# A change to a kernel

A Trainium2 kernel in Tile for eight cores. Each change is traced through the code before it is run; then its result is given, and at the end why.

## The inputs

From the reference program:

~~~python
D_MODEL = 1024
BATCH = 1
SEQ = 1024
DEPTH = 1
MEM_LEN = 256
EPS = 1e-6
SB_HEADS = 16
SB_HEAD_DIM = 64
SB_WIDTH = SB_HEADS * SB_HEAD_DIM
SB_BLOCK = 128
SSD_EXPAND = 2
SSD_INNER = SSD_EXPAND * D_MODEL
SSD_HEAD_DIM = 64
SSD_HEADS = SSD_INNER // SSD_HEAD_DIM
SSD_GROUPS = 4
SSD_HEADS_PER_GROUP = SSD_HEADS // SSD_GROUPS
SSD_STATE = 128
SSD_CONV = 4
SSD_CHUNK = 128
SSD_CONV_DIM = SSD_INNER + 2 * SSD_GROUPS * SSD_STATE
MEM_HEADS = 4
MEM_HEAD_DIM = 256
MEM_WIDTH = MEM_HEADS * MEM_HEAD_DIM
N_BRANCHES = 3
D_FF = 4 * D_MODEL
IN_SIZES = (3 * SB_WIDTH, SSD_INNER, SSD_CONV_DIM, SSD_HEADS, MEM_WIDTH, N_BRANCHES * D_MODEL)
D_IN_PROJ = int(sum(IN_SIZES))
SPLIT_POINTS = tuple(int(v) for v in np.cumsum(IN_SIZES)[:-1])
kernel_name = "hybrid_gated_stickbreak_ssd_memxattn_block"
_drawn_inputs = setup_float32
def setup_float32(seed: int = 0) -> dict:
    key = jax.random.key(0)
    ks = jax.random.split(key, 24)
    nrm = jax.random.normal
    f32 = jnp.float32
    def gain(k, n):
        return 1.0 + 0.05 * nrm(k, (DEPTH, n), f32)
    dt0 = jnp.exp(jax.random.uniform(ks[6], (DEPTH, SSD_HEADS), f32, minval=np.log(1e-3), maxval=np.log(1e-1)))
    dt_bias = dt0 + jnp.log(-jnp.expm1(-dt0))
    return {
        "x": nrm(ks[0], (BATCH, SEQ, D_MODEL), f32),
        "mem": nrm(ks[1], (BATCH, MEM_LEN, D_MODEL), f32),
        "norm_mix_pre": gain(ks[2], D_MODEL),
        "w_in": nrm(ks[3], (DEPTH, D_MODEL, D_IN_PROJ), f32) * D_MODEL ** -0.5,
        "conv_w": nrm(ks[4], (DEPTH, SSD_CONV, SSD_CONV_DIM), f32) * SSD_CONV ** -0.5,
        "conv_b": 0.02 * nrm(ks[5], (DEPTH, SSD_CONV_DIM), f32),
        "dt_bias": dt_bias,
        "a_log": jnp.log(jax.random.uniform(ks[7], (DEPTH, SSD_HEADS), f32, minval=1.0, maxval=16.0)),
        "d_skip": 1.0 + 0.1 * nrm(ks[8], (DEPTH, SSD_HEADS), f32),
        "ssd_norm": gain(ks[9], SSD_INNER),
        "norm_mem": gain(ks[10], D_MODEL),
        "w_mem_kv": nrm(ks[11], (DEPTH, D_MODEL, 2 * MEM_WIDTH), f32) * D_MODEL ** -0.5,
        "w_sb_out": nrm(ks[12], (DEPTH, SB_WIDTH, D_MODEL), f32) * SB_WIDTH ** -0.5,
        "w_ssd_out": nrm(ks[13], (DEPTH, SSD_INNER, D_MODEL), f32) * SSD_INNER ** -0.5,
        "w_mem_out": nrm(ks[14], (DEPTH, MEM_WIDTH, D_MODEL), f32) * MEM_WIDTH ** -0.5,
        "w_o": nrm(ks[15], (DEPTH, D_MODEL, D_MODEL), f32) * D_MODEL ** -0.5,
        "norm_mix_post": gain(ks[16], D_MODEL),
        "norm_mlp_pre": gain(ks[17], D_MODEL),
        "w_up": nrm(ks[18], (DEPTH, D_MODEL, D_FF), f32) * D_MODEL ** -0.5,
        "w_down": nrm(ks[19], (DEPTH, D_FF, D_MODEL), f32) * D_FF ** -0.5,
        "norm_mlp_post": gain(ks[20], D_MODEL),
    }
def setup_float32(seed=0):
    import zlib
    import numpy as np
    out = dict(_drawn_inputs(seed))
    spreads = {}
    factors = {'conv_b': 16.615, 'norm_mem': 8.0, 'd_skip': 7.632, 'ssd_norm': 8.0}
    for name, (base, spread) in spreads.items():
        noise = np.random.default_rng([zlib.crc32(name.encode()), seed]).standard_normal(out[name].shape)
        drawn = base * np.exp(spread * noise) if base else spread * noise
        out[name] = __import__('jax').numpy.asarray(drawn.astype(out[name].dtype))
    for name, factor in factors.items():
        out[name] = (out[name] * factor).astype(out[name].dtype)
    return out
def setup_inputs():
    return {k: jnp.asarray(v).astype(jnp.bfloat16) for k, v in setup_float32(0).items()}
~~~

## The kernel

This version passes the check below.

~~~python
import contextlib
import concourse.bass as bass
from concourse import mybir
BF = mybir.dt.bfloat16
F32 = mybir.dt.float32
AF = mybir.ActivationFunctionType
OP = mybir.AluOpType
AX = mybir.AxisListType
EPS = 1e-6
ALL = [list(range(8))]
def input_shard_spec():
    return {}
def kernel(tc, ins, outs):
    nc = tc.nc
    out = outs[0]
    x = ins["x"][0]
    w_in = ins["w_in"][0].rearrange("(k p) c -> p k c", p=128)
    w_kv = ins["w_mem_kv"][0].rearrange("(k p) c -> p k c", p=128)
    w_sb = ins["w_sb_out"][0].rearrange("(k p) c -> p k c", p=128)
    w_ssd = ins["w_ssd_out"][0].rearrange("(k p) c -> p k c", p=128)
    w_mo = ins["w_mem_out"][0].rearrange("(k p) c -> p k c", p=128)
    w_o = ins["w_o"][0].rearrange("(k p) c -> p k c", p=128)
    w_up = ins["w_up"][0].rearrange("(k p) c -> p k c", p=128)
    w_down = ins["w_down"][0].rearrange("(k p) c -> p k c", p=128)
    pid = nc.sync.partition_id()
    gid = pid // 2
    V, S, G, T = nc.vector, nc.scalar, nc.gpsimd, nc.tensor
    def mm(o, lhsT, rhs, start, stop):
        return T.matmul(o, lhsT, rhs, start=start, stop=stop, skip_group_check=True)
    with tc.sbuf_pool(name="cst", bufs=1) as cst, tc.sbuf_pool(name="act", bufs=1) as act, tc.sbuf_pool(name="tmp", bufs=2) as tmp, \
            tc.sbuf_pool(name="wbig", bufs=8) as wbig, tc.psum_pool(name="ps", bufs=3) as psp, tc.psum_pool(name="pz", bufs=4) as pzp, \
            tc.psum_pool(name="pa", bufs=1) as pap, nc.allow_low_precision(reason="bf16 activations"), \
            nc.allow_non_contiguous_dma(reason="slices"), contextlib.ExitStack() as est:
        def bank(dt=F32, pool=None):
            if pool is None:
                if mode[0] == 2:
                    mode[1] += 1
                    pool = pzp if mode[1] % 7 % 2 else psp
                else:
                    pool = (psp, pzp)[mode[0]]
            return pool.tile([128, 512] if dt == F32 else [128, 1024], dt, tag="b", name="b" + stg[0])
        mode = [2, 0]
        stg = ["0"]
        s2tag = dict(mem0="A", pr="A", mem1="B", prT="B", qT="C", cbm="C", mgb="C", kT="D", kTb="N", bt="D", mgT="D", h1b="E",
                     ysb="F", u2="F", carry0="G", sbr="G", carry1="H", fo="H", carry2="L", carry3="M", ymT="I", qa="J", qr="K")
        def s2(name, shape=(128, 1024), dt=BF):
            return act.tile(list(shape), dt, name=name, tag=s2tag[name])
        def wslot(cols, name):
            return wbig.tile([128, 8, cols], BF, name=name, tag="w")
        def wload(w, c0, cols, off, src=None):
            return nc.sync.dma_start(out=w[:, :, c0:c0 + cols], in_=(src if src is not None else w_in)[:, :, bass.ds(off, cols)])
        prow = cst.tile([40, 128], BF, name="prow")
        nc.scalar.dma_start(out=prow[0:8, :], in_=ins["norm_mix_pre"][0].rearrange("(r c) -> r c", c=128))
        nc.scalar.dma_start(out=prow[8:16, :], in_=ins["norm_mem"][0].rearrange("(r c) -> r c", c=128))
        nc.scalar.dma_start(out=prow[16:24, :], in_=ins["norm_mlp_pre"][0].rearrange("(r c) -> r c", c=128))
        nc.scalar.dma_start(out=prow[24:40, :], in_=ins["ssd_norm"][0].rearrange("(r c) -> r c", c=128))
        xh = {}
        def xload(h):
            xh[h] = wbig.tile([128, 4, 1024], BF, name=f"xh{h}", tag="w")
            for t in range(4):
                nc.sync.dma_start(out=xh[h][:, t, :], in_=x[(4 * h + t) * 128:(4 * h + t + 1) * 128, :])
        xload(1)
        wqk = wslot(384, "wqk")
        wload(wqk, 128, 128, 1024 + pid * 128)
        wload(wqk, 0, 128, pid * 128)
        xload(0)
        wv = wslot(388, "wvdz")
        wload(wv, 0, 128, 2048 + pid * 128)
        wload(wv, 128, 4, 8192 + pid * 4)
        wq, wk, wmq = wqk[:, :, 0:128], wqk[:, :, 128:256], wqk[:, :, 256:384]
        dtb = cst.tile([128, 4], BF, name="dtb")
        nc.sync.dma_start(out=dtb[:], in_=ins["dt_bias"][0, bass.ds(pid * 4, 4)].partition_broadcast(128))
        alg = cst.tile([128, 4], BF, name="alg")
        nc.sync.dma_start(out=alg[:], in_=ins["a_log"][0, bass.ds(pid * 4, 4)].partition_broadcast(128))
        me = []
        for t in range(2):
            mi = s2(f"mem{t}")
            nc.sync.dma_start(out=mi[:], in_=ins["mem"][0, t * 128:(t + 1) * 128, :])
            me.append(mi)
        wkk = wslot(256, "wkk")
        wload(wkk, 0, 128, pid * 128, w_kv)
        wload(wkk, 128, 128, 1024 + pid * 128, w_kv)
        wload(wqk, 256, 128, 8224 + pid * 128)
        wx = wslot(512, "wx")
        wload(wx, 0, 256, 5120 + pid * 256)
        wload(wx, 256, 128, 7168 + gid * 128)
        wload(wx, 384, 128, 7680 + gid * 128)
        crow = cst.tile([20, 128], BF, name="crow")
        cw = ins["conv_w"][0]
        cb = ins["conv_b"]
        for i, off in enumerate((pid * 256, pid * 256 + 128, 2048 + gid * 128, 2560 + gid * 128)):
            nc.sync.dma_start(out=crow[4 * i:4 * i + 4, :], in_=cw[:, bass.ds(off, 128)])
            nc.sync.dma_start(out=crow[16 + i:17 + i, :], in_=cb[:, bass.ds(off, 128)])
        wload(wv, 132, 256, 3072 + pid * 256)
        wg = wslot(384, "wg")
        wload(wg, 0, 384, 9248 + pid * 384)
        dsk = cst.tile([128, 4], BF, name="dsk")
        nc.sync.dma_start(out=dsk[:], in_=ins["d_skip"][0, bass.ds(pid * 4, 4)].partition_broadcast(128))
        xo = act.tile([128, 1024], BF, name="xo")
        nc.sync.dma_start(out=xo[:], in_=x[bass.ds(pid * 128, 128), :])
        gpost = cst.tile([128, 1024], BF, name="gpost")
        gmlp = cst.tile([128, 1024], BF, name="gmlp")
        nc.sync.dma_start(out=gpost[:], in_=ins["norm_mix_post"][0].partition_broadcast(128))
        nc.sync.dma_start(out=gmlp[:], in_=ins["norm_mlp_post"][0].partition_broadcast(128))
        def a2a(dst, src):
            with tc.collective(replica_groups=ALL, shared_outs=[dst], sems=1) as cc:
                cc.remote_dma_broadcast_einops(dst, src, remote_sem=cc.sems[0], rearrange="R p S f -> S p R f")
                cc.wait_inc(cc.sems[0], 16, acquire=[dst])
        chunks = {}
        def big(key, src, shape, tag=None):
            w = act.tile(shape, BF, name="wchunk_" + tag, tag=tag) if tag else wbig.tile(shape, BF, name="wchunk", tag="w")
            nc.sync.dma_start(out=w[:], in_=src)
            chunks[key] = w
        ident = cst.tile([128, 128], BF, name="ident")
        V.memset(ident[:], 1.0)
        tri = cst.tile([128, 128], BF, name="tri")
        V.memset(tri[:], 1.0)
        tril = cst.tile([128, 128], BF, name="tril")
        V.memset(tril[:], 1.0)
        ones = cst.tile([128, 128], BF, name="ones")
        V.memset(ones[:], 1.0)
        umat = cst.tile([128, 128], BF, name="umat")
        V.memset(umat[:], 1.0)
        G.affine_select(out=ident[:], in_=ident[:], compare_op=OP.is_equal, fill=0.0, base=0,
                        pattern=[[-1, 128]], channel_multiplier=1)
        G.affine_select(out=tri[:], in_=tri[:], compare_op=OP.is_ge, fill=0.0, base=0,
                        pattern=[[1, 128]], channel_multiplier=-1)
        G.affine_select(out=tril[:], in_=tril[:], compare_op=OP.is_gt, fill=0.0, base=0,
                        pattern=[[1, 128]], channel_multiplier=-1)
        G.affine_select(out=umat[:], in_=umat[:], compare_op=OP.is_gt, fill=0.0, base=0,
                        pattern=[[-1, 128]], channel_multiplier=1)
        nones = cst.tile([128, 128], BF, name="nones")
        V.memset(nones[:], -1.0)
        ntri = cst.tile([128, 128], BF, name="ntri")
        V.tensor_scalar(ntri[:], tril[:], 1.0, None, op0=OP.subtract)
        nmask = cst.tile([128, 128], BF, name="nmask")
        V.tensor_scalar(nmask[:], tril[:], 1.0, 1e30, op0=OP.subtract, op1=OP.mult)
        nhalf = cst.tile([128, 16], F32, name="nhalf")
        V.memset(nhalf[:], -0.5)
        epsc = cst.tile([128, 1], F32, name="epsc")
        V.memset(epsc[:], EPS)
        prm = cst.tile([128, 64], F32, name="prm")
        pp = bank(BF)
        T.transpose(pp[:, 0:40], prow[:], ident[0:40, 0:40])
        V.tensor_copy(prm[:, 0:40], pp[:, 0:40])
        g_mix, g_mem, g_mlp, g_ssd = prm[:, 0:8], prm[:, 8:16], prm[:, 16:24], prm[:, 24:40]
        exps, silus = [], []
        def switch(name, before):
            pre = S.preload_act_table_set(name)
            for i in before:
                tc.add_manual_dep(pre.ins, i.ins.name, mybir.DependencyInfo(
                    mybir.DependencyClass.NoSync, mybir.DependencyReason.DATA), reason="table set")
            est.enter_context(tc.issue_after(pre.ins))
        switch("natural_log_exp_and_others", [])
        stg[0] = "nrm"
        def rstd_pool(ms, n, nm):
            r = tmp.tile([128, n], F32, name="rs_" + nm, tag="rs_" + nm)
            G.tensor_scalar(r[:], ms, EPS, None, op0=OP.add)
            G.tensor_tensor(r[:], r[:], nhalf[:, 0:n], op=OP.pow)
            return r
        def norm_T(src, dst, gain, i):
            junk = tmp.tile([128, 1024], BF, name="junk", tag="junk", bufs=1)
            ms = tmp.tile([128, 1], F32, name="ms", tag="ms")
            S.activation(junk[:], src[:], AF.Square, scale=1.0 / 32.0, accum_out=ms[:])
            r = rstd_pool(ms[:], 1, "n")
            un = tmp.tile([128, 1024], BF, name="un", tag="un")
            V.tensor_scalar(un[:], src[:], r[:], None, op0=OP.mult)
            p = bank(BF)
            for k in range(8):
                T.transpose(p[:, k * 128:(k + 1) * 128], un[:, k * 128:(k + 1) * 128], ident[:])
            V.tensor_tensor(dst, p[:].rearrange("p (k t) -> p k t", k=8),
                            gain.unsqueeze(2).to_broadcast([128, 8, 128]), op=OP.mult)
        uTh = [act.tile([128, 8, 512], BF, name=f"uT{i}", tag=f"uT{i}") for i in range(2)]
        def uTs(k, t0, nt):
            o = t0 % 4 * 128
            return uTh[t0 // 4][:, k, o:o + nt * 128]
        def in_norm(h, pool):
            xs = xh[h]
            ms = tmp.tile([128, 4], F32, name="ms4_", tag="ms4_")
            for t in range(4):
                if t % 2:
                    j_ = tmp.tile([128, 1024], BF, name="jkb", tag="un")
                    V.scalar_tensor_tensor(j_[:], xs[:, t, :], 1.0 / 1024, xs[:, t, :], op0=OP.mult, op1=OP.mult,
                                           accum_out=ms[:, t:t + 1])
                else:
                    j_ = tmp.tile([128, 1024], BF, name="jka", tag="junk", bufs=1)
                    S.activation(j_[:], xs[:, t, :], AF.Square, scale=1.0 / 32.0, accum_out=ms[:, t:t + 1])
            S.activation(ms[:], ms[:], AF.Ln, bias=epsc[:])
            S.activation(ms[:], ms[:], AF.Exp, scale=-0.5)
            for t in range(4):
                V.tensor_scalar(xs[:, t, :], xs[:, t, :], ms[:, t:t + 1], None, op0=OP.mult)
            for k2 in range(4):
                p = bank(BF, pool)
                for t in range(4):
                    for kk in range(2):
                        k = 2 * k2 + kk
                        T.transpose(p[:, kk * 512 + t * 128:kk * 512 + (t + 1) * 128], xs[:, t, k * 128:(k + 1) * 128], ident[:])
                for kk in range(2):
                    k = 2 * k2 + kk
                    if kk:
                        V.tensor_scalar(uTh[h][:, k, :], p[:, kk * 512:kk * 512 + 512], g_mix[:, k:k + 1], None, op0=OP.mult)
                    else:
                        S.activation(uTh[h][:, k, :], p[:, kk * 512:kk * 512 + 512], AF.Copy, scale=g_mix[:, k:k + 1])
        qT = s2("qT")
        kT = [s2("kT"), s2("kTb")]
        vt = act.tile([128, 2, 8, 128], BF, name="vt", tag="vt")
        for i in range(2):
            G.memset(kT[i][64 - 64 * i:128 - 64 * i, :], 0.0)
            G.memset(vt[:, i, :, 64 - 64 * i:128 - 64 * i], 0.0)
        dtr = act.tile([128, 8, 4], F32, name="dtr")
        def proj_qkv(h):
            stg[0] = "qk"
            for w in (wk, wq):
                p = bank()
                for k in range(8):
                    mm(p[:], w[:, k, :], uTs(k, h * 4, 4), k == 0, k == 7)
                hs = slice(h * 512, (h + 1) * 512)
                with tc.high_priority():
                    if w is wk:
                        V.tensor_copy(kT[0][0:64, hs], p[0:64, :])
                        S.activation(kT[1][64:128, hs], p[64:128, :], AF.Copy)
                    else:
                        V.tensor_scalar(qT[:, hs], p[:], 0.125, None, op0=OP.mult)
            stg[0] = "vdt"
            for t in range(4 * h + 3, 4 * h - 1, -1):
                p = bank()
                for k in range(8):
                    mm(p[:, 0:132], uTs(k, t, 1), wv[:, k, 0:132], k == 0, k == 7)
                with tc.high_priority():
                    V.tensor_copy(vt[:, 0, t, 0:64], p[:, 0:64])
                    S.activation(vt[:, 1, t, 64:128], p[:, 64:128], AF.Copy)
                with tc.high_priority():
                    V.tensor_tensor(dtr[:, t, :], p[:, 128:132], dtb[:], op=OP.add)
        mode[0] = 0
        in_norm(1, pzp)
        proj_qkv(1)
        stg[0] = "sb"
        ysb = s2("ysb", (128, 8, 128))
        carry = [s2(f"carry{i}") for i in range(4)]
        for c in carry:
            G.memset(c[:], 0.0)
        yacc = [pap.tile([128, 512], F32, name=f"yacc{0}", tag="ya")]
        for ch in (1, 0):
            ya = yacc[0] if ch == 1 else pap.tile([128, 512], F32, name="yacc1", tag="ya")
            first = [True, True]
            for kb in range(4 * ch + 3, -1, -1):
                if ch == 1 and kb == 3:
                    stg[0] = "nrm"
                    with tc.high_priority():
                        in_norm(0, psp)
                        proj_qkv(0)
                    stg[0] = "sb"
                q0 = max(kb * 128, ch * 512)
                n = (ch + 1) * 512 - q0
                o = q0 - ch * 512
                diag = kb >= 4 * ch
                for i in range(2):
                    z = pzp.tile([128, 512], F32, tag="b", name="zb")
                    mm(z[:, 0:n], kT[i][:, kb * 128:(kb + 1) * 128], qT[:, q0:q0 + n], True, not diag)
                    if diag:
                        mm(z[:, 0:128], ident[:], nmask[:], False, True)
                    e = tmp.tile([128, 512], BF, name="e", tag="e", bufs=4)
                    S.activation(e[:, 0:n], z[:, 0:n], AF.Exp)
                    V.tensor_scalar(e[:, 0:n], e[:, 0:n], 2.0 ** 50, None, op0=OP.min)
                    ll = e
                    S.activation(ll[:, 0:n], e[:, 0:n], AF.Ln, bias=1.0)
                    V.tensor_tensor(ll[:, 0:n], z[:, 0:n], ll[:, 0:n], op=OP.max)
                    last = kb == 4 * ch + 3
                    nc_ = n - 128 if diag else n
                    mm(z[:, 0:n], ntri[:], ll[:, 0:n], False, nc_ == 0)
                    c, cn = carry[i + 2 * (kb % 2)], carry[i + 2 * ((kb + 1) % 2)]
                    if nc_ > 0:
                        mm(z[:, n - nc_:n], nones[:], c[:, q0 + n - nc_:q0 + n], False, True)
                    if kb > 0:
                        V.tensor_tensor(cn[:, q0:q0 + n], c[:, q0:q0 + n], ll[:, 0:n], op=OP.add)
                    wt = tmp.tile([128, 512], BF, name="wt", tag="wt", bufs=4)
                    exps.append(S.activation(wt[:, 0:n], z[:, 0:n], AF.Exp))
                    mm(ya[:, o:512], vt[:, i, kb, :], wt[:, 0:n], first[0], kb == 0 and i == 1)
                    first[0] = False
            V.tensor_copy(ysb[:, 4 * ch:4 * ch + 4, :], ya[:].rearrange("p (c t) -> p c t", c=4))
        stg[0] = "ssdt"
        dt = act.tile([128, 32], F32, name="dt")
        da = act.tile([128, 32], BF, name="da")
        dtf = dtr[:].rearrange("p c h -> p (c h)")
        de = tmp.tile([128, 32], F32, name="de")
        with tc.high_priority():
            S.activation(de[:], dtf, AF.Exp)
            V.tensor_scalar(de[:], de[:], 2.0 ** 50, None, op0=OP.min)
            S.activation(dt[:], de[:], AF.Ln, bias=1.0)
            V.tensor_tensor(dt[:], dt[:], dtf, op=OP.max)
            na = cst.tile([128, 4], F32, name="na")
            S.activation(na[:], alg[:], AF.Exp)
            V.tensor_scalar(na[:], na[:], -1.0, None, op0=OP.mult)
            V.tensor_tensor(da[:].rearrange("p (c h) -> p c h", c=8), dt[:].rearrange("p (c h) -> p c h", c=8),
                            na[:].unsqueeze(1).to_broadcast([128, 8, 4]), op=OP.mult)
        p = bank()
        mm(p[:, 0:32], tri[:], da[:], True, False)
        mm(p[:, 32:64], umat[:], da[:], False, False)
        mm(p[:, 64:96], ones[:], da[:], False, True)
        ex = act.tile([128, 3, 8, 4], F32, name="ex")
        with tc.high_priority():
            S.activation(ex[:].rearrange("p a c h -> p (a c h)"), p[:, 0:96], AF.Exp)
        stg[0] = "memq"
        qa = s2("qa", (128, 8, 128))
        for h in (0, 1):
            p = bank()
            for k in range(8):
                mm(p[:], wmq[:, k, :], uTs(k, h * 4, 4), k == 0, k == 7)
            with tc.high_priority():
                V.tensor_scalar(qa[:, h * 4:h * 4 + 4, :], p[:].rearrange("p (a b) -> p a b", a=4), 1.0 / 16, None,
                                op0=OP.mult)
        qr = s2("qr", (128, 8, 128))
        a2a(qr[:], qa[:])
        pp = bank(BF)
        T.transpose(pp[:, 0:20], crow[:], ident[0:20, 0:20])
        with tc.high_priority():
            V.tensor_copy(prm[:, 40:60], pp[:, 0:20])
        dg = cst.tile([128, 16, 128], BF, name="dg")
        with tc.high_priority():
            for i in range(16):
                G.tensor_scalar(dg[:, i, :], ident[:], prm[:, 40 + i:41 + i], None, op0=OP.mult)
        stg[0] = "kv"
        mT = act.tile([128, 8, 256], BF, name="mT", tag="mT")
        for t in range(2):
            with tc.high_priority():
                norm_T(me[t], mT[:, :, t * 128:(t + 1) * 128], g_mem, t)
        kvm = act.tile([128, 512], BF, name="kvm")
        p = bank()
        for k in range(8):
            mm(p[:, 0:256], wkk[:, k, 0:128], mT[:, k, :], k == 0, False)
        for t in range(2):
            for k in range(8):
                mm(p[:, 256 + t * 128:384 + t * 128], mT[:, k, t * 128:(t + 1) * 128], wkk[:, k, 128:256], False,
                   k == 7)
        with tc.high_priority():
            V.tensor_copy(kvm[:], p[:])
        kva = act.tile([128, 8, 512], BF, name="kva", tag="xc")
        with tc.collective(replica_groups=ALL, shared_outs=[kva[:]], sems=1) as cc:
            inc = cc.remote_dma_broadcast_einops(kva[:], kvm[:], remote_sem=cc.sems[0], repeat="R p f -> S p R f")
            cc.wait_inc(cc.sems[0], 16, acquire=[kva[:]])
        stg[0] = "xbc"
        xr = act.tile([128, 4, 1027], BF, name="xr", tag="xr")
        V.memset(xr[:, :, 0:3], 0.0)
        xc = act.tile([128, 4, 1024], BF, name="xc", tag="xc")
        dec = act.tile([128, 8, 4, 128], BF, name="dec", tag="dec")
        def seg(c):
            dtri = tmp.tile([128, 4, 128], BF, name="dtri", tag="dtri")
            with tc.high_priority():
                G.tensor_tensor(dtri[:], tri[:].unsqueeze(1).to_broadcast([128, 4, 128]),
                                da[:, 4 * c:4 * c + 4].unsqueeze(2).to_broadcast([128, 4, 128]), op=OP.mult)
            p = bank()
            mm(p[:], umat[:], dtri[:].rearrange("p a b -> p (a b)"), True, True)
            with tc.high_priority():
                exps.append(S.activation(dec[:, c, :, :].rearrange("p a b -> p (a b)"), p[:], AF.Exp))
        def mem_attn():
            stg[0] = "memattn"
            pr = s2("pr", (128, 4, 256))
            nmx = tmp.tile([128, 4], F32, name="nmx")
            sm = tmp.tile([128, 4], F32, name="sm")
            for h2 in range(2):
                p = bank()
                for hh in range(2):
                    h = 2 * h2 + hh
                    for j in range(2):
                        mm(p[:, hh * 256:(hh + 1) * 256], qr[:, 2 * h + j, :], kva[:, 2 * h + j, 0:256],
                           hh == 0 and j == 0, j == 1)
                V.tensor_reduce(nmx[:, 2 * h2:2 * h2 + 2], p[:].rearrange("p (a b) -> p a b", a=2), axis=AX.X, op=OP.max)
                V.tensor_scalar(nmx[:, 2 * h2:2 * h2 + 2], nmx[:, 2 * h2:2 * h2 + 2], -1.0, None, op0=OP.mult)
                for hh in range(2):
                    h = 2 * h2 + hh
                    exps.append(S.activation(pr[:, h, :], p[:, hh * 256:(hh + 1) * 256], AF.Exp, bias=nmx[:, h:h + 1],
                                             accum_out=sm[:, h:h + 1]))
            V.reciprocal(sm[:], sm[:])
            V.tensor_tensor(pr[:], pr[:], sm[:].unsqueeze(2).to_broadcast([128, 4, 256]), op=OP.mult)
            prT = s2("prT", (128, 8, 128))
            p = bank(BF)
            for h in range(4):
                for j in range(2):
                    T.transpose(p[:, (2 * h + j) * 128:(2 * h + j + 1) * 128], pr[:, h, j * 128:(j + 1) * 128], ident[:])
            V.tensor_copy(prT[:].rearrange("p a b -> p (a b)"), p[:])
            ymT = s2("ymT", (128, 8, 128))
            for h2 in range(2):
                p = bank()
                for q in range(4):
                    s = h2 * 4 + q
                    h = s // 2
                    for j in range(2):
                        mm(p[:, q * 128:(q + 1) * 128], kva[:, s, 256 + j * 128:384 + j * 128], prT[:, 2 * h + j, :],
                           q == 0 and j == 0, j == 1)
                V.tensor_copy(ymT[:, h2 * 4:h2 * 4 + 4, :], p[:].rearrange("p (a b) -> p a b", a=4))
            return ymT
        wl = [wx[:, :, j * 128:(j + 1) * 128] for j in range(4)]
        for h in range(2):
            if h == 1:
                ymT = mem_attn()
            for j in range(4):
                stg[0] = "xbc"
                p = bank()
                for k in range(8):
                    mm(p[:], wl[j][:, k, :], uTs(k, h * 4, 4), k == 0, k == 7)
                with tc.high_priority():
                    V.tensor_copy(xr[:, j, 3 + h * 512:3 + (h + 1) * 512], p[:])
                seg(h * 4 + j)
        sbr = s2("sbr", (128, 8, 128))
        a2a(sbr[:], ysb[:])
        switch("silu_and_others", exps)
        stg[0] = "conv"
        for h in range(2):
            for j in (2, 3, 0, 1):
                p = bank()
                for w in range(4):
                    mm(p[:], dg[:, j * 4 + w, :], xr[:, j, w + h * 512:w + h * 512 + 512], w == 0, w == 3)
                silus.append(
                    S.activation(xc[:, j, h * 512:(h + 1) * 512], p[:], AF.Silu, bias=prm[:, 56 + j:57 + j]))
        stg[0] = "ssd"
        mode[0] = 1
        cbm = s2("cbm", (128, 8, 128))
        for c2 in range(2):
            p = bank()
            for cc in range(4):
                c = c2 * 4 + cc
                mm(p[:, cc * 128:(cc + 1) * 128], xc[:, 2, c * 128:(c + 1) * 128],
                   xc[:, 3, c * 128:(c + 1) * 128], cc == 0, cc == 3)
            V.tensor_tensor(cbm[:, c2 * 4:c2 * 4 + 4, :], p[:].rearrange("p (a b) -> p a b", a=4),
                            tri[:].unsqueeze(1).to_broadcast([128, 4, 128]), op=OP.mult)
        dcol = cst.tile([128, 2], F32, name="dcol")
        dsv = dsk[:].rearrange("p (t i) -> p t i", t=2)
        V.tensor_copy(dcol[0:64, :], dsv[0:64, :, 0])
        V.tensor_copy(dcol[64:128, :], dsv[64:128, :, 1])
        ddg = cst.tile([128, 2, 128], BF, name="ddg")
        for i in range(2):
            V.tensor_scalar(ddg[:, i, :], ident[:], dcol[:, i:i + 1], None, op0=OP.mult)
        xdt = act.tile([128, 8, 256], BF, name="xdt", tag="xdt")
        xe = act.tile([128, 8, 256], BF, name="xe", tag="xe")
        bt = s2("bt", (128, 8, 128))
        for c2 in range(4):
            p = bank(BF)
            for cc in range(2):
                for j in range(3):
                    c = 2 * c2 + cc
                    T.transpose(p[:, cc * 384 + j * 128: cc * 384 + (j + 1) * 128],
                                xc[:, j, c * 128:(c + 1) * 128], ident[:])
            for cc in range(2):
                c = 2 * c2 + cc
                V.tensor_tensor(xdt[:, c, :].rearrange("p (h d) -> p h d", h=4),
                                p[:, cc * 384:cc * 384 + 256].rearrange("p (h d) -> p h d", h=4),
                                dt[:, 4 * c:4 * c + 4].unsqueeze(2).to_broadcast([128, 4, 64]), op=OP.mult)
                G.tensor_tensor(xe[:, c, :].rearrange("p (h d) -> p h d", h=4),
                                xdt[:, c, :].rearrange("p (h d) -> p h d", h=4),
                                ex[:, 1, c, :].unsqueeze(2).to_broadcast([128, 4, 64]), op=OP.mult)
            S.activation(bt[:, 2 * c2:2 * c2 + 2, :],
                         p[:, 0:768].rearrange("p (c a) -> p c a", c=2)[:, :, 256:384], AF.Copy)
        hst = act.tile([128, 256], F32, name="hst")
        V.memset(hst[:], 0.0)
        hy = act.tile([128, 2, 8, 256], BF, name="hy", tag="xr")
        hb, yg = hy[:, 0, :, :], hy[:, 1, :, :]
        for c in range(7):
            p = bank()
            mm(p[:, 0:256], bt[:, c, :], xe[:, c, :], True, True)
            V.tensor_tensor(hst[:].rearrange("p (h d) -> p h d", h=4), hst[:].rearrange("p (h d) -> p h d", h=4),
                            ex[:, 2, c, :].unsqueeze(2).to_broadcast([128, 4, 64]), op=OP.mult)
            V.tensor_tensor(hst[:], hst[:], p[:, 0:256], op=OP.add)
            G.tensor_copy(hb[:, c + 1, :], hst[:])
        for c in range(8):
            V.tensor_tensor(dec[:, c, :, :], dec[:, c, :, :], cbm[:, c, :].unsqueeze(1).to_broadcast([128, 4, 128]), op=OP.mult)
            p = bank()
            for i in range(2):
                mm(p[:, i * 128:(i + 1) * 128], xc[:, i, c * 128:(c + 1) * 128], ddg[:, i, :], i == 0, False)
            for h in range(4):
                mm(p[:, h * 64:(h + 1) * 64], dec[:, c, h, :], xdt[:, c, h * 64:(h + 1) * 64], False, False)
            if c > 0:
                mm(p[:, 256:512], xc[:, 3, c * 128:(c + 1) * 128], hb[:, c, :], False, True)
                yt = tmp.tile([128, 256], F32, name="yt", tag="yt")
                V.tensor_tensor(yt[:].rearrange("p (h d) -> p h d", h=4),
                                p[:, 256:512].rearrange("p (h d) -> p h d", h=4),
                                ex[:, 0, c, :].unsqueeze(2).to_broadcast([128, 4, 64]), op=OP.mult)
                V.tensor_tensor(yg[:, c, :], yt[:], p[:, 0:256], op=OP.add)
            else:
                V.tensor_copy(yg[:, c, :], p[:, 0:256])
        stg[0] = "z"
        mode[0] = 0
        zs = act.tile([128, 8, 256], BF, name="zs")
        for t in range(8):
            p = bank()
            for k in range(8):
                mm(p[:, 0:256], uTs(k, t, 1), wv[:, k, 132:388], k == 0, k == 7)
            silus.append(S.activation(zs[:, t, :], p[:, 0:256], AF.Silu))
            G.tensor_tensor(yg[:, t, :], yg[:, t, :], zs[:, t, :], op=OP.mult)
        ssr = act.tile([128, 8, 256], BF, name="ssr")
        a2a(ssr[:], yg)
        stg[0] = "gate"
        ga = act.tile([128, 8, 384], BF, name="ga", tag="ga")
        gr = act.tile([128, 8, 384], BF, name="gr")
        for t in range(8):
            p = bank()
            for k in range(8):
                mm(p[:, 0:384], uTs(k, t, 1), wg[:, k, :], k == 0, k == 7)
            silus.append(S.activation(ga[:, t, :], p[:, 0:384], AF.Tanh, scale=0.5))
            G.tensor_scalar(ga[:, t, :], ga[:, t, :], 0.5, 0.5, op0=OP.mult, op1=OP.add)
        a2a(gr[:], ga[:])
        switch("natural_log_exp_and_others", silus)
        mode[0] = 2
        stg[0] = "outp"
        gc = gr[:].rearrange("p a b -> p (a b)")
        def gate(b, h):
            return gc[:, b * 1024 + h * 512:b * 1024 + h * 512 + 512]
        mg = act.tile([128, 1024], F32, name="mg", tag="xe")
        mgb = s2("mgb", (128, 1024))
        for h in range(2):
            big(("sb", h), w_sb[:, :, h * 512:(h + 1) * 512], [128, 8, 512])
        for h in range(2):
            big(("mo", h), w_mo[:, :, h * 512:(h + 1) * 512], [128, 8, 512])
        for h in range(2):
            for kk in range(2):
                big(("sd", h, kk), w_ssd[:, kk * 8:kk * 8 + 8, h * 512:(h + 1) * 512], [128, 8, 512])
        for bi, key, src in ((0, "sb", sbr), (2, "mo", ymT)):
            for h in range(2):
                hs = slice(h * 512, (h + 1) * 512)
                p = bank()
                for k in range(8):
                    mm(p[:], src[:, k, :], chunks[(key, h)][:, k, :], k == 0, k == 7)
                if bi == 0:
                    V.tensor_tensor(mg[:, hs], p[:], gate(bi, h), op=OP.mult)
                else:
                    tt = tmp.tile([128, 512], F32, name="tt", tag="tt")
                    V.tensor_tensor(tt[:], p[:], gate(bi, h), op=OP.mult)
                    G.tensor_tensor(mg[:, hs], mg[:, hs], tt[:], op=OP.add)
        stg[0] = "ssdn"
        sst = act.tile([128, 16, 128], BF, name="sst", tag="xdt")
        msg = tmp.tile([128, 4], F32, name="msg")
        junk = tmp.tile([128, 1024], BF, name="junk", tag="junk", bufs=1)
        for g in range(4):
            S.activation(junk[:, 0:512], ssr[:, 2 * g:2 * g + 2, :].rearrange("p a b -> p (a b)"), AF.Square,
                         scale=512.0 ** -0.5, accum_out=msg[:, g:g + 1])
        rg = rstd_pool(msg[:], 4, "g")
        for g in range(4):
            V.tensor_scalar(ssr[:, 2 * g:2 * g + 2, :], ssr[:, 2 * g:2 * g + 2, :], rg[:, g:g + 1], None, op0=OP.mult)
        for h in range(2):
            p = bank(BF)
            for j in range(8):
                s = h * 4 + j // 2
                T.transpose(p[:, j * 128:(j + 1) * 128], ssr[:, s, (j % 2) * 128:(j % 2 + 1) * 128], ident[:])
            V.tensor_tensor(sst[:, h * 8:h * 8 + 8, :], p[:].rearrange("p (a b) -> p a b", a=8),
                            g_ssd[:, h * 8:h * 8 + 8].unsqueeze(2).to_broadcast([128, 8, 128]), op=OP.mult)
        stg[0] = "outp"
        for h in range(2):
            hs = slice(h * 512, (h + 1) * 512)
            p = bank()
            for k in range(16):
                mm(p[:], sst[:, k, :], chunks[("sd", h, k // 8)][:, k % 8, :], k == 0, k == 15)
            tt = tmp.tile([128, 512], F32, name="tt", tag="tt")
            V.tensor_tensor(tt[:], p[:], gate(1, h), op=OP.mult)
            V.tensor_tensor(mgb[:, hs], mg[:, hs], tt[:], op=OP.add)
        def transp4(src, dst, gain, h):
            p = bank(BF)
            for k in range(4):
                T.transpose(p[:, k * 128:(k + 1) * 128], src[:, (4 * h + k) * 128:(4 * h + k + 1) * 128], ident[:])
            pv = p[:, 0:512].rearrange("p (a b) -> p a b", a=4)
            if gain is None:
                S.activation(dst[:, 4 * h:4 * h + 4, :], pv, AF.Copy)
            else:
                V.tensor_tensor(dst[:, 4 * h:4 * h + 4, :], pv,
                                gain[:, 4 * h:4 * h + 4].unsqueeze(2).to_broadcast([128, 4, 128]), op=OP.mult)
        def rstd_act(ms, scale, nm):
            r = tmp.tile([128, 1], F32, name="ra_" + nm)
            S.activation(r[:], ms, AF.Ln, scale=scale, bias=epsc[:])
            S.activation(r[:], r[:], AF.Exp, scale=-0.5)
            return r
        stg[0] = "wo"
        mgT = s2("mgT", (128, 8, 128))
        for h in range(2):
            transp4(mgb, mgT, None, h)
        for h in range(2):
            big(("o", h), w_o[:, :, h * 512:(h + 1) * 512], [128, 8, 512], f"uT{h}")
        ms2 = tmp.tile([128, 2], F32, name="ms2")
        po = []
        po = [bank(), bank()]
        mg2 = act.tile([128, 1024], F32, name="mg2", tag="xe")
        for kh in range(2):
            for h in range(2):
                for k in range(4 * kh, 4 * kh + 4):
                    mm(po[h][:], mgT[:, k, :], chunks[("o", h)][:, k, :], k == 0, k == 7)
        for h in range(2):
            hs = slice(h * 512, (h + 1) * 512)
            jk = tmp.tile([128, 512], BF, name="jk", tag="e", bufs=4)
            S.activation(jk[:], po[h][:], AF.Square, scale=1.0 / 32, accum_out=ms2[:, h:h + 1])
            V.tensor_tensor(mg2[:, hs], po[h][:], gpost[:, hs], op=OP.mult)
        V.tensor_tensor(ms2[:, 0:1], ms2[:, 0:1], ms2[:, 1:2], op=OP.add)
        rm = rstd_act(ms2[:, 0:1], 1.0, "m")
        h1 = act.tile([128, 1024], F32, name="h1", tag="mT")
        h1b = s2("h1b", (128, 1024))
        u2 = s2("u2", (128, 8, 128))
        for h in range(2):
            hs = slice(h * 512, (h + 1) * 512)
            V.scalar_tensor_tensor(h1b[:, hs], mg2[:, hs], rm[:], xo[:, hs], op0=OP.mult, op1=OP.add)
            transp4(h1b, u2, g_mlp, h)
        for h in range(2):
            hs = slice(h * 512, (h + 1) * 512)
            G.tensor_scalar(h1[:, hs], mg2[:, hs], rm[:], None, op0=OP.mult)
            G.tensor_tensor(h1[:, hs], h1[:, hs], xo[:, hs], op=OP.add)
        stg[0] = "ffn"
        ms3 = tmp.tile([128, 1], F32, name="ms3")
        junk2 = tmp.tile([128, 1024], BF, name="junk2", tag="junk", bufs=1)
        S.activation(junk2[:], h1[:], AF.Square, scale=1.0 / 32, accum_out=ms3[:])
        c2_ = tmp.tile([128, 1], F32, name="c2_")
        V.tensor_scalar(c2_[:], ms3[:], EPS, None, op0=OP.add)
        V.reciprocal(c2_[:], c2_[:])
        c4_ = tmp.tile([128, 1], F32, name="c4_")
        V.tensor_tensor(c4_[:], c2_[:], c2_[:], op=OP.mult)
        ht = act.tile([128, 32, 128], BF, name="ht", tag="xc")
        for j in range(8):
            big(("up", j), w_up[:, :, j * 512:(j + 1) * 512], [128, 8, 512], {0: "dec"}.get(j))
        for j in range(8):
            big(("dn", j), w_down[:, j * 4:j * 4 + 4, :], [128, 4, 1024])
        for j in range(8):
            w = chunks[("up", j)]
            p = bank()
            for q in range(4):
                for k in range(8):
                    mm(p[:, q * 128:(q + 1) * 128], w[:, k, q * 128:(q + 1) * 128], u2[:, k, :],
                       q == 0 and k == 0, k == 7)
            rl = tmp.tile([128, 512], F32, name="rl", tag="tt")
            S.activation(rl[:], p[:], AF.Relu)
            V.tensor_tensor(ht[:, j * 4:j * 4 + 4, :].rearrange("p a b -> p (a b)"), rl[:], rl[:], op=OP.mult)
        pd = [bank(), bank()]
        for j in range(8):
            w = chunks[("dn", j)]
            for h, q in ([(h, q) for h in range(2) for q in range(4)] if j == 7 else [(h, q) for q in range(4) for h in range(2)]):
                k = j * 4 + q
                if True:
                    mm(pd[h][:], ht[:, k, :], w[:, q, h * 512:(h + 1) * 512], k == 0, k == 31)
        ms4 = tmp.tile([128, 2], F32, name="ms4")
        for h in range(2):
            jk = tmp.tile([128, 1024], BF, name="jk", tag="junk", bufs=1)
            S.activation(jk[:, 0:512], pd[h][:], AF.Square, scale=1.0 / 32, accum_out=ms4[:, h:h + 1])
        V.tensor_tensor(ms4[:, 0:1], ms4[:, 0:1], ms4[:, 1:2], op=OP.add)
        rf = rstd_act(ms4[:, 0:1], c4_[:], "f")
        V.tensor_tensor(rf[:], rf[:], c2_[:], op=OP.mult)
        fo = s2("fo", (128, 2, 512))
        foa = [act.tile([128, 8, 512], BF, name=f"foa{i}", tag=f"uT{i}") for i in range(2)]
        with tc.collective(replica_groups=ALL, shared_outs=[t[:] for t in foa], sems=2) as cc:
            for h in range(2):
                hs = slice(h * 512, (h + 1) * 512)
                tt = tmp.tile([128, 512], F32, name="tt", tag="tt")
                V.scalar_tensor_tensor(tt[:], pd[h][:], rf[:], gmlp[:, hs], op0=OP.mult, op1=OP.mult)
                V.tensor_tensor(fo[:, h, :], tt[:], h1[:, hs], op=OP.add)
                cc.remote_dma_broadcast_einops(foa[h][:], fo[:, h, :], remote_sem=cc.sems[h], repeat="R p f -> S p R f")
            for h in range(2):
                cc.wait_inc(cc.sems[h], 16, acquire=[foa[h][:]])
        ov = out[0].rearrange("(r p) c -> p r c", p=128)
        for h in range(2):
            for q in range(2):
                (nc.sync if q else nc.scalar).dma_start(out=ov[:, 4 * q:4 * q + 4, h * 512:(h + 1) * 512],
                                                        in_=foa[h][:, 4 * q:4 * q + 4, :])
~~~

## The check

Each version is built for the chip and then run in the instruction-level simulator with its race detector on. The run must end, and the outputs must be finite and agree with the reference within bounds. A version can fail by a data race, a semaphore race, a deadlock, NaN or inf, wrong values, a read of memory that it has not written, or a refusal by the build. The simulator fills memory that was never written with NaN and refuses most reads of bytes that still belong to an earlier tile. Tile gives a tile its slot at its first write; tiles of one tag take their slots in the order in which the code first writes them, while other ready work may be reordered; a deadlock over slots is found when the kernel is built.

## Change 1, to the kernel above

~~~diff
--- before.py
+++ after.py
@@ -317,7 +317,7 @@
             V.tensor_copy(prm[:, 40:60], pp[:, 0:20])
         dg = cst.tile([128, 16, 128], BF, name="dg")
         with tc.high_priority():
-            for i in range(16):
+            for i in range(8, 16):
                 G.tensor_scalar(dg[:, i, :], ident[:], prm[:, 40 + i:41 + i], None, op0=OP.mult)
         stg[0] = "kv"
         mT = act.tile([128, 8, 256], BF, name="mT", tag="mT")
@@ -352,6 +352,7 @@
             mm(p[:], umat[:], dtri[:].rearrange("p a b -> p (a b)"), True, True)
             with tc.high_priority():
                 exps.append(S.activation(dec[:, c, :, :].rearrange("p a b -> p (a b)"), p[:], AF.Exp))
+        yms = [None]
         def mem_attn():
             stg[0] = "memattn"
             pr = s2("pr", (128, 4, 256))
@@ -372,13 +373,17 @@
                                              accum_out=sm[:, h:h + 1]))
             V.reciprocal(sm[:], sm[:])
             V.tensor_tensor(pr[:], pr[:], sm[:].unsqueeze(2).to_broadcast([128, 4, 256]), op=OP.mult)
+            yield
+            stg[0] = "memattn"
             prT = s2("prT", (128, 8, 128))
             p = bank(BF)
             for h in range(4):
                 for j in range(2):
                     T.transpose(p[:, (2 * h + j) * 128:(2 * h + j + 1) * 128], pr[:, h, j * 128:(j + 1) * 128], ident[:])
             V.tensor_copy(prT[:].rearrange("p a b -> p (a b)"), p[:])
-            ymT = s2("ymT", (128, 8, 128))
+            yield
+            stg[0] = "memattn"
+            ymT = yms[0] = s2("ymT", (128, 8, 128))
             for h2 in range(2):
                 p = bank()
                 for q in range(4):
@@ -388,25 +393,44 @@
                         mm(p[:, q * 128:(q + 1) * 128], kva[:, s, 256 + j * 128:384 + j * 128], prT[:, 2 * h + j, :],
                            q == 0 and j == 0, j == 1)
                 V.tensor_copy(ymT[:, h2 * 4:h2 * 4 + 4, :], p[:].rearrange("p (a b) -> p a b", a=4))
-            return ymT
+            yield
+        xcv = act.tile([128, 2, 1024], BF, name="xcv", tag="zs")
+        def conv_pool(h, j):
+            acc = tmp.tile([128, 512], F32, name="acc", tag="tt")
+            for w in range(4):
+                src = xr[:, j, w + h * 512:w + h * 512 + 512]
+                cwv = prm[:, 40 + 4 * j + w:41 + 4 * j + w]
+                if w == 0:
+                    G.tensor_scalar(acc[:], src, cwv, None, op0=OP.mult)
+                else:
+                    G.scalar_tensor_tensor(xcv[:, j, h * 512:(h + 1) * 512] if w == 3 else acc[:], src, cwv, acc[:],
+                                           op0=OP.mult, op1=OP.add)
         wl = [wx[:, :, j * 128:(j + 1) * 128] for j in range(4)]
-        for h in range(2):
-            if h == 1:
-                ymT = mem_attn()
+        ma = mem_attn()
+        for h in range(2):
             for j in range(4):
+                if h * 4 + j in (4, 6, 7):
+                    next(ma)
                 stg[0] = "xbc"
                 p = bank()
                 for k in range(8):
                     mm(p[:], wl[j][:, k, :], uTs(k, h * 4, 4), k == 0, k == 7)
                 with tc.high_priority():
                     V.tensor_copy(xr[:, j, 3 + h * 512:3 + (h + 1) * 512], p[:])
+                if j < 2:
+                    conv_pool(h, j)
                 seg(h * 4 + j)
+        ymT = yms[0]
         sbr = s2("sbr", (128, 8, 128))
         a2a(sbr[:], ysb[:])
         switch("silu_and_others", exps)
         stg[0] = "conv"
         for h in range(2):
             for j in (2, 3, 0, 1):
+                hs = slice(h * 512, (h + 1) * 512)
+                if j < 2:
+                    silus.append(S.activation(xc[:, j, hs], xcv[:, j, hs], AF.Silu, bias=prm[:, 56 + j:57 + j]))
+                    continue
                 p = bank()
                 for w in range(4):
                     mm(p[:], dg[:, j * 4 + w, :], xr[:, j, w + h * 512:w + h * 512 + 512], w == 0, w == 3)
@@ -479,7 +503,7 @@
                 V.tensor_copy(yg[:, c, :], p[:, 0:256])
         stg[0] = "z"
         mode[0] = 0
-        zs = act.tile([128, 8, 256], BF, name="zs")
+        zs = act.tile([128, 8, 256], BF, name="zs", tag="zs")
         for t in range(8):
             p = bank()
             for k in range(8):
~~~

### Trace

1. The hunks, in the diff's order.
 - `dg` loop: `range(16)` becomes `range(8, 16)`, so blocks 0..7 of `dg` (tag `dg`) lose their writer.
 - `yms = [None]`: a Python list that carries `ymT` out.
 - `mem_attn` becomes a generator with three `yield`s. The same tiles remain: `pr` (A), `prT` (B), `ymT` (I), `nmx` and `sm` in `tmp`, and banks from `bank()`.
 - New `xcv`, [128, 2, 1024] BF, tag `zs`. New `conv_pool` on GpSimd with `acc`, [128, 512] F32, in `tmp` tag `tt`; it reads `xr` and `prm[:, 40:48]`.
 - xbc loop: `next(ma)` at trips 4, 6 and 7, and `conv_pool(h, j)` for j < 2.
 - conv loop: j < 2 takes Silu straight from `xcv`, with no bank.
 - `zs` gets an explicit tag `zs`.

2. Does anything still read `dg` blocks 0..7? The remaining reader is `mm(p[:], dg[:, j * 4 + w, :], ...)`, reached only after `if j < 2: ... continue`. With j = 2 the indices are 8..11, with j = 3 they are 12..15. The loop `range(8, 16)` writes exactly those eight. No unwritten block is read.

3. Generator trips. `h * 4 + j` runs 0..7. Trip 4 runs the scores, Exp, reciprocal and multiply, up to the first `yield`. Trip 6 runs the eight transposes into `prT`. Trip 7 sets `yms[0]`, runs both `h2` halves and stops at the third `yield`. Three `next` calls meet three `yield`s, so no StopIteration arises. `ymT = yms[0]` after the loop is a tile whose writes are already traced. No `yield` sits inside a `with`, so no priority context leaks.

4. Does splitting attention make a slot cycle in `psp`? At that point `mode[0]` is 0, so `bank()` takes tag `b` of `psp`, three slots. The order from trip 4 is: scores h2=0, scores h2=1, xbc 4, seg 4, xbc 5, seg 5, prT bank, xbc 6, seg 6, two ymT banks, xbc 7, seg 7. The score banks need `qr` and `kva`, whose collectives come earlier in the code, and are released by the reduce and the Exps. An xbc bank is released by `V.tensor_copy` into `xr`, a seg bank by its Exp into `dec`. The prT bank needs `pr`, produced only from the earlier score banks. Every release depends on earlier tiles, so no cycle forms.

5. `kva` and `xc` share tag `xc`. The last reads of `kva` are the ymT matmuls of trip 7; the first write of `xc` is a Silu in the conv loop, later. The attention Exps are appended to `exps` on trip 4, before `switch("silu_and_others", exps)`. The table set is therefore changed after them.

6. `conv_pool` by hand. First trip h=0, j=0: w=0 reads `xr[:, 0, 0:512]` and `prm[:, 40:41]`; w=1 reads 1:513 and column 41; w=3 reads 3:515 and column 43, writing `xcv[:, 0, 0:512]`. Columns 0:3 come from `V.memset(xr[:, :, 0:3], 0.0)`, and 3:515 from the copy just above the call. Middle trip h=0, j=1: `prm` columns 44..47. Last call h=1, j=1: w=0 reads 512:1024 and w=3 reads 515:1027; 512:515 came from the h=0 copy and 515:1027 from the h=1 copy, which ends at 3 + 1024 = 1027. All reads are written and in bounds.

7. Are the taps the right ones? The diagonal form used `prm[:, 40 + i]` at i = 4j + w; `40 + 4 * j + w` is the same column. `crow` rows 4i..4i+3 hold `conv_w` and rows 16..19 the biases, so Silu's `56 + j` is right too. `prm[:, 40:60]` is filled before the `dg` stage. The sum stays fp32 in `acc`; only w=3 rounds to BF, a rounding of the size `xc` itself takes afterwards. Values hold.

8. Are the new GpSimd operands legal? `xr`, `prm`, `acc` and `xcv` are all SBUF, so the Trainium skill's PSUM page, which bars GpSimd from PSUM, is satisfied. All start at partition 0, and column starts are multiples of their element size. A [128, 1] fp32 scalar on GpSimd already appears in the `dg` line. `G.scalar_tensor_tensor` is new on this engine; the Trainium skill does not say whether that opcode is refused there, and no printed line refuses it.

9. Can the in-place `acc` go stale? Each call is a chain w=0..3 over the same partitions. The Trainium skill's GPSIMD page warns that consecutive Pool instructions do not synchronise cores when one reads partitions a different core wrote. Here core k reads and writes only its own sixteen partitions of `acc`, and Tile also tracks the dependence and adds needed waits. The neighbouring `dtri` multiply in `seg` touches other tiles. The V copy into `xr` to the Pool read is a tracked cross-engine dependence.

10. Slots of `tt`: two of 2048 bytes. Four `acc` tiles take them in code order; the third needs the first's release, which follows its w=3 write. Later `tt` and `rl` tiles have the same size. No consumer of a freed `acc` remains.

11. Tag `zs`: `xcv` is 2·1024·2 = 4096 bytes and `zs` is 8·256·2 = 4096 bytes, so nothing grows. `xcv` is first written in the xbc loop. Its last readers are the four Silus of the conv loop, each reading an (h, j) half written in step 6. `zs` is first written in the z stage, after them. Those Silus need `xcv`, `prm`, the `xc` slot and the table switch with the Exps before it, none of which waits on `zs`. The block cannot close on itself.

12. Tag `xr`: `hy` succeeds `xr`. Its first write, `G.tensor_copy(hb[:, c + 1, :], hst[:])`, must follow the release of `xr`, which now counts the Pool reads as well as the j = 2, 3 matmuls. All precede it. The new Silus join `silus`, so the switch back to the exp table follows them.

13. Weighing: no unordered access, slot cycle or unwritten read was found. The riskiest new access is the conv loop's read of `xcv` in a slot later taken by `zs`; it is closed by the w=3 write into every half and by `zs` first being written in the later z stage. The residual doubt is the build's acceptance of `scalar_tensor_tensor` on GpSimd. The forecast is a pass.

Verdict before the run: it passes the check (chance of passing: 83 in 100).

### Result

The version was refused by the build.

~~~text
ValueError: I-945: Engine Pool is invalid for TensorScalarPtr instruction. Must be DVE. A scalar_tensor_tensor runs only on the Vector engine (DVE), and the compiler refuses the program. Use nc.vector.scalar_tensor_tensor
~~~

## Trying a fix

The message refuses a TensorScalarPtr instruction on engine Pool: a `scalar_tensor_tensor` runs only on the Vector engine. Change 1 adds the only such Pool call, `G.scalar_tensor_tensor` in `conv_pool`, reached first at h=0, j=0, w=1. Step 8 had left that opcode open. The other printed `scalar_tensor_tensor` calls start with `V`. The repair has to supply multiply and add with instructions this kernel already issues on Pool, `G.tensor_scalar` and `G.tensor_tensor`. Moving the call to `V` would give up the Pool convolution. The product needs its own tile. By count, SBUF already holds about 212,300 of about 212,800 bytes per partition, so a new tag of 2 x 2048 bytes would not fit. The product therefore takes the second slot of `tt`.

~~~diff
--- before.py
+++ after.py
@@ -398,4 +398,5 @@
         def conv_pool(h, j):
             acc = tmp.tile([128, 512], F32, name="acc", tag="tt")
+            prd = tmp.tile([128, 512], F32, name="prd", tag="tt")
             for w in range(4):
                 src = xr[:, j, w + h * 512:w + h * 512 + 512]
@@ -404,6 +405,6 @@
                     G.tensor_scalar(acc[:], src, cwv, None, op0=OP.mult)
                 else:
-                    G.scalar_tensor_tensor(xcv[:, j, h * 512:(h + 1) * 512] if w == 3 else acc[:], src, cwv, acc[:],
-                                           op0=OP.mult, op1=OP.add)
+                    G.tensor_scalar(prd[:], src, cwv, None, op0=OP.mult)
+                    G.tensor_tensor(xcv[:, j, h * 512:(h + 1) * 512] if w == 3 else acc[:], acc[:], prd[:], op=OP.add)
         wl = [wx[:, :, j * 128:(j + 1) * 128] for j in range(4)]
         ma = mem_attn()
~~~

Both instructions have Pool precedents with SBUF operands, and the fp32 sum keeps its taps and order. Each call writes `acc` at w=0 and `prd` at w=1, filling the two `tt` slots. The next call's tiles wait only for this call's last add, which needs no later tile, so no slot cycle forms. SBUF does not grow. Rewrites of `prd` follow tracked reads on the same partitions. A fault hidden behind the refusal, in scheduling or in `xcv`, is the remaining risk. Chance of passing: 87 in 100.

The patched version passed the check.

The run confirms that the build accepts `G.tensor_scalar` followed by `G.tensor_tensor` and that nothing behind the refusal fails the check; the patched version was not run on a chip. The patch cures the fault for the check and keeps the convolution on GpSimd. It gives up the second `tt` slot as room for the next call's `acc`, and each call issues seven Pool instructions instead of four. No other printed line needs mending. The byte total was counted by hand and not tested.

## Why change 1 failed

The deciding rule is the build's own: an opcode has to be legal on the engine that issues it, whatever the order, slots or values. Before the change these taps ran as TensorE matmuls over `dg`, and GpSimd only scaled `ident` with `G.tensor_scalar`. `conv_pool` runs in four calls with three of the refused instructions each, twelve in all.

On a chip. The build refuses this version, so no program exists and nothing reaches a chip.

The trace in hindsight. Step 8 went wrong. It singled out the right line, "`G.scalar_tensor_tensor` is new on this engine", then closed on "no printed line refuses it", which is the absence of a rule. Step 13 kept this as a residual doubt and still forecast a pass.

The precedent it used, the `dg` line, is a `tensor_scalar` and says nothing of a two-tensor form with a pointer scalar. The printed kernel gave a hint, though no proof: all three of its scalar_tensor_tensor calls, in `in_norm`, for `h1b` and for the final `tt`, are `V.`. For `h1`, the same kind of multiply-and-add is split on GpSimd into `G.tensor_scalar` and then `G.tensor_tensor`, the form that the patched version takes.

The counts of `dg` blocks, generator trips, `xr` columns and `zs` bytes recheck as written. Step 10 holds for the failing version; in the patched version each call fills both `tt` slots, so already the second `acc` waits for a release.

To carry over. When a change moves arithmetic to GpSimd, check each opcode by itself against that engine: scalar_tensor_tensor is accepted only on Vector, and a `tensor_scalar` already running on GpSimd is no evidence for it.
